# A change to a kernel

A Trainium2 kernel in raw Bass. Each change is traced through the code before it is run; then its result is given, and at the end why.

## The inputs

From the reference program:

~~~python
D_MODEL = 1024
BATCH = 1
SEQ = 256
DEPTH = 1
CHUNK = 64
Q_BLOCK = 128
N_MEM = 256
MIX_WIDTH = D_MODEL
FOX_WIDTH = MIX_WIDTH // 2
HGRN_WIDTH = MIX_WIDTH - FOX_WIDTH
FOX_HEAD_DIM = 64
FOX_HEADS = FOX_WIDTH // FOX_HEAD_DIM
HGRN_KEY_DIM = 128
HGRN_HEADS = HGRN_WIDTH // HGRN_KEY_DIM
HGRN_VAL_DIM = HGRN_WIDTH // HGRN_HEADS
X_HEADS = 4
X_HEAD_DIM = D_MODEL // X_HEADS
D_FF = 4 * D_MODEL
EPS = 1e-6
SPLITS = (FOX_WIDTH, FOX_WIDTH, FOX_WIDTH, FOX_HEADS, HGRN_WIDTH, HGRN_WIDTH, HGRN_WIDTH, HGRN_WIDTH)
IN_COLS = sum(SPLITS)
MEM_TOKENS = 256
N_MEM_HEADS = 4
DH_MEM = 128
MEM_WIDTH = N_MEM_HEADS * DH_MEM
N_DIFF_HEADS = 8
DH_DIFF = 64
DIFF_Q_WIDTH = N_DIFF_HEADS * 2 * DH_DIFF
DIFF_V_WIDTH = N_DIFF_HEADS * 2 * DH_DIFF
POOL_WINDOWS = (2, 4, 8, 16)
POOL_GROUPS = len(POOL_WINDOWS)
POOL_GROUP_WIDTH = 128
POOL_WIDTH = POOL_GROUPS * POOL_GROUP_WIDTH
N_BRANCHES = 3
D_FF_2 = 2816
CONV_WIDTH = 3
NORM_EPS = 1e-6
_drawn_inputs = setup_inputs
def setup_inputs(seed=0):
    out = dict(first_inputs(seed))
    for name, value in second_inputs(seed + 1).items():
        if name != "x":
            out[name + "_2"] = value
    return out
def setup_inputs(seed=0):
    import zlib
    import numpy as np
    out = dict(_drawn_inputs(seed))
    spreads = {}
    factors = {'norm_mix_g': 2.892,
     'hgrn_lb_logits': 8.0,
     'hgrn_norm_g': 5.323,
     'norm_x_g': 8.0,
     'norm_mem_g': 8.0,
     'lambda_q1_2': 64.0,
     'lambda_k1_2': 3.225,
     'lambda_q2_2': 22.04,
     'norm_mem_2': 8.0,
     'conv_b_2': 3.411,
     'norm_ff_g': 8.0,
     'lambda_k2_2': 8.0,
     'subln_g_2': 8.0,
     'pool_scale_2': 8.0}
    for name, (base, spread) in spreads.items():
        noise = np.random.default_rng([zlib.crc32(name.encode()), seed]).standard_normal(out[name].shape)
        drawn = base * np.exp(spread * noise) if base else spread * noise
        out[name] = __import__('jax').numpy.asarray(drawn.astype(out[name].dtype))
    for name, factor in factors.items():
        out[name] = (out[name] * factor).astype(out[name].dtype)
    return out
~~~

## The kernel

This version passes the check below. Parts that the changes do not touch are left out, as marked.

~~~python
from contextlib import ExitStack
import concourse.bass as bass
from concourse import mybir
F32 = mybir.dt.float32
F32R = mybir.dt.float32r
U32 = mybir.dt.uint32
BF16 = mybir.dt.bfloat16
ALU = mybir.AluOpType
ACT = mybir.ActivationFunctionType
AX = mybir.AxisListType.X
P = 128
D = 1024
KT = D // P
T = 256
TT = T // P
# ... lines 16 to 20 left out
NT2 = FF2 // P
RING = 3
SLAB = 2048
NEG = -1e30
EPS = 1e-6
# ... lines 26 to 30 left out
def plan(w):
    slabs, first = [], {}
    def cols(name, wt, c0, n, nk=8, c=256, evac="act", k0=0):
        first[name] = len(slabs)
# ... lines 35 to 38 left out
        first[name] = len(slabs)
# ... lines 40 to 44 left out
        first[name] = len(slabs)
# ... lines 46 to 83 left out
def two_blocks(nc, w, out):
# ... lines 85 to 88 left out
    slabs, first = plan(w)
    NS = len(slabs)
# ... lines 91 to 98 left out
    with ExitStack() as ctx:
        def sem(name):
            return ctx.enter_context(nc.semaphore(name))
# ... lines 102 to 106 left out
        whi = sb("whi", [P, RING, SLAB], F32R)
# ... lines 108 to 111 left out
        xn = sb("xn", [P, TT, D])
        junk = sb("junk", [P, 512], BF16)
        kmT = sb("kmT", [P, 4, T])
        vm = sb("vm", [P, TT, 512])
        ident = sb("ident", [P, P])
        cols = sb("cols", [P, 256])
        negF = sb("negF", [P, T], F32R)
        pick = sb("pick", [P, FOX_H], F32R)
        dg = sb("dg", [P, TT, P])
        ss = sb("ss", [P, 10, 2, 2])
        rs = sb("rs", [P, 10, 2])
        half_neg = sb("half_neg", [P, 16])
# ... lines 124 to 183 left out
        with ExitStack() as r5:
            gpost = sb("gpost", [P, D], at=r5)
            yhi = sb("yhi", [P, KT, T], F32R, at=r5)
            ylo = sb("ylo", [P, KT, T], F32R, at=r5)
            mixf = sb("mixf", [P, 512], at=r5)
            vhi = sb("vhi", [P, NT2, T], F32R, at=r5)
            vlo = sb("vlo", [P, NT2, T], F32R, at=r5)
# ... lines 191 to 193 left out
        tb = ctx.enter_context(nc.psum_tensor("tb", [P, 4, 512], F32))
        acc = ctx.enter_context(nc.psum_tensor("acc", [P, 2, TT, 512], F32))
        names = ["norm_mix_g", "norm_x_g", "norm_mem_g", "norm_ff_g", "norm_mix_pre_2", "norm_mem_2", "norm_ffn_pre_2"]
        C = {n: 8 * i + (8 if i else 0) for i, n in enumerate(names)}
        C["pool_scale_2"], C["lb"], C["hgrn_norm_g"], C["subln_g_2"], C["conv_b_2"] = 64, 8, 68, 69, 70
        C["final_norm_g"], C["conv_w_2"] = 114, 122
        NC0, NCW = 122, 132
        raw_landed = [sem(f"raw_landed{i}") for i in range(RING)]
        hi_ready, lo_ready, slab_done = sem("hi_ready"), sem("lo_ready"), sem("slab_done")
        act_emptied, dve_emptied = sem("act_emptied"), sem("dve_emptied")
        x_in = [sem(f"x_in{q}") for q in range(4)]
        first_rows_in, piece_hi, piece_lo = sem("first_rows_in"), sem("piece_hi"), sem("piece_lo")
        piece_in = {(r, p): sem(f"piece_in{r}_{p}") for r in range(RING) for p in range(3)}
        spread_made, spread_kept, x_scaled = sem("spread_made"), sem("spread_kept"), sem("x_scaled")
        rows_in, lam_in, bias_in, mem_in, mem2_in = (sem(n) for n in "rows_in lam_in bias_in mem_in mem2_in".split())
        pw_in, gfin_in, gpost_in, gpost2_in, stored = (sem(n) for n in "pw_in gfin_in gpost_in gpost2_in stored".split())
        act_link, dve_link, pool_link = sem("act_link"), sem("dve_link"), sem("pool_link")
        warm_ready = sem("warm_ready")
# ... lines 212 to 217 stand in the diff
        hg = sems("hg", "ln sf sq qs d e z prod merged out sq2 ss rs rec rd gsig gg kk")
        fx = sems("fx", "z l F")
        fox = sems("fox", "scores read max exp p pt ptc pv pvhi pvlo")
        cr = sems("cr", "scores max exp p pt ptc pv pvhi pvlo")
        df = sems("df", "scores read max exp p pt ptc pv o")
        me = sems("me", "scores max exp p pt ptc pv pvhi pvlo")
        ffn = sems("ffn", "sq hi lo")
        pl = sems("pl", "ready mm hi lo")
        lamx, oss, ors, gx, gates_ready, h_ready, post_made = (
            sem(n) for n in "lamx oss ors gx gates_ready h_ready post_made".split())
        mix = sems("mix", "f hi lo")
        cvs = sems("cvs", "base tap1 y gelu f hi lo")
        FILL, g0 = {}, 0
        BY_TILE = ("h4",)
# ... lines 232 to 234 left out
        NORM = {n: i for i, n in enumerate(["x", "mem", "mem2", "h1", "h2", "h3", "x2", "mix", "h4", "end"])}
        SRC = {n: 4 * i for i, n in enumerate(["h1", "h2", "x2", "h4", "end"])}
        SS = {n: 4 * i for i, n in enumerate(["x", "mem", "mem2", "h1", "h2", "h3", None, "mix", "h4", "end"])}
        RS = {n: 2 * i for i, n in enumerate(["x", "mem", "mem2", "h1", "h2", "h3", "mix", "h4", "end"])}
        DG = {n: 2 * i for i, n in enumerate(["mem", "mem2", "h4"])}
# ... lines 240 to 245 left out
        QUARTERS = [(t, c) for t in range(TT) for c in range(2)]
# ... lines 247 to 255 left out
        def wait_quarter(engine, n, q):
            if q < 3:
                engine.wait_ge(part_done, PARTS[n] + q + 1)
            else:
                engine.wait_ge(slab_done, n + 1)
        LEVELS = 9
        def slab(t, n, nk):
            return t[:, n % RING, :nk * slabs[n][3]].rearrange("p (k c) -> p k c", k=nk)
# ... lines 264 to 267 left out
        def low_slab(n, nk):
            return low(n).rearrange("p (k c) -> p k c", k=nk)
        def fill_steps(name):
            g0, n = FILL[name]
            if name not in BY_TILE:
                return [(g0 + g + 1, g, slice(0, T)) for g in range(n)]
            return [(g0 + 4 * t + g + 1, g, slice(t * P, t * P + P)) for t in range(TT) for g in range(4)]
        def fill_bank(name, g):
            b = BANKS[name][g % len(BANKS[name])]
            return tb[:, b, :] if b < 4 else acc[:, (b - 4) // 2, b % 2, :]
        def cross_bank(i):
# ... lines 279 to 284 stand in the diff
            w = slabs[n][2] * slabs[n][3] // PIECES[n]
            return slice(p * w, p * w + w)
        def turn_steps(name, q):
            t, c = BY_HALF[q]
            return [(FILL[name][0] + 2 * q + j + 1, 2 * c + j, turn_bank(2 * q + j), slice(t * P, t * P + P)) for j in range(2)]
        def turn_bank(step):
            return tb[:, 2 + step % 4, :] if step % 4 < 2 else acc[:, 0, step % 2, :]
        factor_r = dg[:, :, :].rearrange("p t c -> p (t c)")
        both_r = dg[:, :, :].rearrange("p (a t) c -> p a (t c)", a=1).broadcast_to([P, 2, T])
        def quarter(t, q, order=QUARTERS):
            tt, c = order[q]
            return t[:, tt, c * 512:c * 512 + 512]
# ... lines 297 to 299 left out
        START = {"x": 16, "rec": 32, "h1": 16, "h2": 16, "x2": 16, "a": 16, "h4": 16}
        def home(room, name):
            return room[:, START[name]:START[name] + KT * T].rearrange("p (k t) -> p k t", k=KT)
        XHI = {n: home(xhi_room, n) for n in START}
        XLO = {n: home(xlo_room, n) for n in START}
        block = ctx.enter_context(nc.Block())
        @block.sync
        def _(sp):
            def load(n, src=None, wait=None):
                if n >= RING:
                    sp.wait_ge(lo_ready, n - RING + 1 if wait is None else wait)
# ... lines 311 to 321 left out
            def loop(name, src, iters):
                n0 = first[name]
# ... lines 324 to 326 left out
            def load_x(q):
                t, c = QUARTERS[q]
                sp.dma_start(quarter(h, q), w["x"][t * P:t * P + P, c * 512:c * 512 + 512]).then_inc(x_in[q], 16)
            def load_piece(n, p):
# ... lines 331 to 336 left out
                sp.dma_start(slab(raw, n, nk)[:, k, :], ap[:, k, :]).then_inc(landed_at, 16)
# ... lines 338 to 346 left out
            for n in names[1:]:
                sp.dma_start(fs[C[n]:C[n] + 8, 0, 0:P], w[n].rearrange("a (k p) -> (a k) p", p=P)).then_inc(rows_in, 16)
# ... lines 349 to 360 left out
            for i, n in enumerate(("lambda_q1_2", "lambda_k1_2", "lambda_q2_2", "lambda_k2_2")):
                sp.dma_start(fpt[:, 0, 64 * i:64 * i + 64], w[n].broadcast_to([P, 64])).then_inc(lam_in, 16)
# ... lines 363 to 381 left out
        def _(pool):
# ... lines 383 to 402 left out
            def diagonal(name, t):
                if DG[name] and t == 0:
                    pool.wait_ge(fil["t"], sum(FILL[[m for m in DG if DG[m] == DG[name] - 2][0]]))
                k = NORM[name]
                pool.wait_ge(nrm["rs"], RS[name] + t + 1)
                pool.tensor_scalar(dg[:, t, :], ident[:, :], rs[:, k, t:t + 1], None, ALU.mult).then_inc(nrm["dg"], 1)
            def rms(name):
                k = NORM[name]
                for t in range(TT):
                    pool.wait_ge(nrm["ss"], SS[name] + 2 * t + 2)
                    link(pool.tensor_scalar(rs[:, k, t:t + 1], ss[:, k, t, 0:1], ss[:, k, t, 1:2], EPS, ALU.add, ALU.add))
                    pool.tensor_tensor(rs[:, k, t:t + 1], rs[:, k, t:t + 1], half_neg[:, 0:1], ALU.pow).then_inc(nrm["rs"], 1)
                    if name in DG:
                        diagonal(name, t)
            def scale_cross():
# ... lines 418 to 422 left out
                pool.tensor_scalar(rden[:, 0, 2:4], rs[:, k, :], -1.0, None, ALU.mult).then_inc(nrm["rs"], 2)
            def square_scale():
                k = NORM["h2"]
                pool.wait_ge(nrm["ss"], SS["h2"] + 4)
# ... lines 427 to 429 left out
                pool.tensor_tensor(rs[:, k, :], rs[:, k, :], rs[:, k, :], ALU.mult).then_inc(nrm["rs"], 2)
            def gain_fin():
                pool.wait_ge(gfin_in, 16)
                for q, (t, c) in enumerate(BY_HALF):
                    pool.wait_ge(nrm["src"], SRC["x2"] + q + 1)
                    pool.tensor_tensor(quarter(xn, q, BY_HALF), quarter(h, q, BY_HALF), gbc[:, c * 512:c * 512 + 512], ALU.mult)\
                        .then_inc(gained_fin, 1)
            def rms_twice(name):
                k = NORM[name]
                pool.wait_ge(nrm["ss"], SS[name] + 8)
# ... lines 440 to 448 left out
                pool.tensor_scalar(rden[:, 2, 2:4], both, -(P ** -0.5), None, ALU.mult).then_inc(nrm["rs"], 2)
# ... lines 450 to 456 left out
            pool.sem_inc(consts_ready, 1)
            pool.wait_ge(fil["t"], FILL["x"][0] + 4)
            pool.dma_start(xn[:, :, :], w["mem"].rearrange("(t p) c -> p t c", p=P)).then_inc(mem_in, 16)
# ... lines 460 to 470 left out
            pool.wait_ge(fil["t"], FILL["mem"][0] + 4)
            pool.dma_start(xn[:, :, :], w["mem_2"].rearrange("(t p) c -> p t c", p=P)).then_inc(mem2_in, 16)
# ... lines 473 to 485 left out
            pool.wait_ge(hg["ss"], 1)
            link(pool.tensor_scalar(small[:, 8:16], small[:, 0:8], 1.0 / P, EPS, ALU.mult, ALU.add))
            pool.tensor_tensor(small[:, 8:16], small[:, 8:16], half_neg[:, 0:8], ALU.pow).then_inc(hg["rs"], 1)
# ... lines 489 to 505 left out
            pool.sem_inc(consts_ready, 1)
            pool.wait_ge(dve_emptied, dve_evacs[first["up"] + 1])
            for g, win in enumerate(POOL_W):
# ... lines 509 to 511 left out
                    link(pool.tensor_tensor(dst[:, PAD:], src[:, PAD:], src[:, PAD - width:PAD + T - width], ALU.add))
                    src, width, b = dst, 2 * width, 1 - b
                n = win - 1
                dst = uw[:, b, :]
                pool.tensor_scalar(dst[:, PAD + n:], src[:, PAD + n:], 1.0 / win, 0.0, ALU.mult, ALU.add)
                link(pool.tensor_tensor(dst[:, PAD:PAD + n], src[:, PAD:PAD + n], rcnt[:, 0:n], ALU.mult))
                link(pool.tensor_tensor(upad[:, g, PAD:], dst[:, PAD:], upad[:, g, PAD:], ALU.subtract))
            pool.sem_inc(pl["ready"], 1)
            pool.wait_ge(oss, 1)
            link(pool.tensor_scalar(small[:, 32:48], small[:, 16:32], 1.0 / P, EPS, ALU.mult, ALU.add))
# ... lines 522 to 531 stand in the diff
                pe.matmul(o, a_hi, b_hi, start=start, stop=False)
                pe.matmul(o, a_hi, b_lo, start=False, stop=False)
                return pe.matmul(o, a_lo, b_hi, start=False, stop=stop)
            def split_ready(n, value=None):
                pe.wait_ge(hi_ready, n + 1 if value is None else value)
                pe.wait_ge(lo_ready, n + 1 if value is None else value)
            def emptied(n):
                if slabs[n][4] == "act":
                    pe.wait_ge(act_emptied, act_evacs[n])
                else:
                    pe.wait_ge(dve_emptied, dve_evacs[n])
            def t_slab(n, hi, lo, bank, value=None, fresh=None):
                split_ready(n, value)
                nk = slabs[n][2]
                a_hi, a_lo = slab(whi, n, nk), low_slab(n, nk)
                for c in range(slabs[n][3] // P):
                    o = tb[:, bank + c // 2, (c % 2) * T:(c % 2) * T + T]
                    for k in range(nk):
                        if fresh and c == 0 and k % 2 == 0:
                            pe.wait_ge(fil["lo"], sum(FILL[fresh]) - 3 + k // 2)
                        last = mm3(o, a_hi[:, k, c * P:(c + 1) * P], a_lo[:, k, c * P:(c + 1) * P],
                                   hi[:, k, :], lo[:, k, :], k == 0, k == nk - 1)
                last.then_inc(slab_done, 1)
            def half_slab(n, hi, lo, k0, pair):
                split_ready(n)
                b_hi, b_lo = slab(whi, n, 4), low_slab(n, 4)
                for t in range(TT):
                    o = acc[:, pair, t, :]
                    for k in range(4):
                        a = (k0 + k, slice(t * P, t * P + P))
                        last = mm3(o, hi[:, a[0], a[1]], lo[:, a[0], a[1]], b_hi[:, k, :], b_lo[:, k, :],
                                   k0 + k == 0, k0 + k == 7)
                last.then_inc(slab_done, 1)
            def row_slab(n, hi, lo, k0, nk_all):
                split_ready(n)
                b_hi, b_lo = slab(whi, n, 2), low_slab(n, 2)
                for t in range(TT):
                    for c in range(2):
                        o = acc[:, c, t, :]
                        for k in range(2):
                            a = slice(t * P, t * P + P)
                            last = mm3(o, hi[:, k0 + k, a], lo[:, k0 + k, a], b_hi[:, k, c * 512:c * 512 + 512],
                                       b_lo[:, k, c * 512:c * 512 + 512], k0 + k == 0, k0 + k == nk_all - 1)
# ... lines 575 to 580 stand in the diff
                        pe.wait_ge(fil["lo"], count - len(BANKS[name]))
                    o = fill_bank(name, g)
                    for k in range(2):
                        for t in range(TT):
                            last = pe.transpose(o[:, k * T + t * P:k * T + t * P + P],
                                                src[:, t, (g * 2 + k) * P:(g * 2 + k + 1) * P], ident[:, :])
                    last.then_inc(fil["t"], 1)
            def fill_norm(name, src):
                g0 = FILL[name][0]
                if g0:
                    pe.wait_ge(fil["lo"], g0)
                for t in range(TT):
                    pe.wait_ge(nrm["dg"], DG[name] + t + 1)
                    for g in range(4):
                        if name in BY_TILE and t:
                            pe.wait_ge(fil["lo"], g0 + g + 1)
                        for k in range(2):
                            f = 2 * g + k
                            last = pe.matmul(fill_bank(name, g)[:, k * T + t * P:k * T + t * P + P], src[:, t, f * P:f * P + P],
                                             dg[:, t, :], start=True, stop=True)
                        if name in BY_TILE or t:
                            last.then_inc(fil["t"], 1)
            def turn(name, q):
                pe.wait_ge(nrm["src"], SRC[name] + q + 1)
                if q >= 2:
                    pe.wait_ge(fil["lo"], FILL[name][0] + 2 * q - 2)
                t = BY_HALF[q][0]
                for _, g, bank, _ in turn_steps(name, q):
                    for k in range(2):
                        last = pe.transpose(bank[:, k * P:k * P + P], h[:, t, (2 * g + k) * P:(2 * g + k + 1) * P], ident[:, :])
                    last.then_inc(fil["t"], 1)
            def last_row_slab(name, hi, lo, k0=6):
                n = TURNED[name]
                split_ready(n)
                b_hi, b_lo = slab(whi, n, 2), low_slab(n, 2)
                for q, (t, c) in enumerate(BY_HALF):
# ... lines 617 to 619 left out
                    last.then_inc(part_done if q < 3 else slab_done, 1)
                    if q:
                        turn(name, q - 1)
            def first_slab(name, bank):
# ... lines 624 to 626 left out
                def half(c, half_k):
                    for k in range(4 * half_k, 4 * half_k + 4):
                        if c == 0 and k % 2 == 0:
                            pe.wait_ge(fil["lo"], FILL[name][0] + (3, 4, 7, 8)[k // 2])
# ... lines 631 to 638 left out
                half(1, 1).then_inc(slab_done, 1)
            def filled(name):
                g0, n = FILL[name]
                pe.wait_ge(fil["hi"], g0 + n)
                pe.wait_ge(fil["lo"], g0 + n)
            def keep_clock(n, bank=tb[:, 3, 0:P]):
                for _ in range(n):
                    pe.transpose(bank, ident[:, :], ident[:, :])
# ... lines 647 to 652 left out
            pe.transpose(acc[:, 0, 0, 0:16], fs[0:16, 0, 0:P], ident[0:16, 0:16]).then_inc(cols_t, 1)
            for g in range(4):
# ... lines 655 to 663 left out
                last.then_inc(fil["t"], 1)
            def piece_slab(n):
                nk, w = slabs[n][2], slabs[n][2] // PIECES[n]
                a_hi, a_lo, x_hi, x_lo = slab(whi, n, nk), low_slab(n, nk), XHI["x"], XLO["x"]
                for p in range(PIECES[n]):
# ... lines 669 to 673 left out
                    if n == 0:
                        pe.wait_ge(fil["lo"], p + 1)
# ... lines 676 to 679 left out
                last.then_inc(slab_done, 1)
# ... lines 681 to 888 left out
            def t_loop(name, iters, fresh):
                n0 = first[name]
# ... lines 891 to 898 left out
            n0 = first["w1"] + 1
# ... lines 900 to 1013 left out
            pe.wait_ge(gx, 1)
            pe.wait_ge(me["pvlo"], 4)
            fill_rows("a", xn)
            for j in range(2):
                emptied(first["pb"] + 1 - j)
                t_slab(first["mb"] + j, ohi, olo, 2 * j)
            filled("a")
            emptied(first["mb"])
            for j in range(4):
# ... lines 1023 to 1042 stand in the diff
            def link(ins):
                count[0] += 1
                ins.then_inc(act_link, 1)
                act.wait_ge(act_link, count[0])
            def hi(n, value=None):
                if n >= NS:
                    return
                if value is None:
                    act.wait_ge(raw_landed[n % RING], landed[n])
                    if n >= RING:
                        act.wait_ge(slab_done, n - RING + 1)
                else:
                    act.wait_ge(raw_landed[n % RING], value[0])
                    act.wait_ge(slab_done, value[1])
                m = slabs[n][2] * slabs[n][3]
                act.activation(whi[:, n % RING, :m], raw[:, n % RING, :m], ACT.Copy).then_inc(hi_ready, 1)
            def loop_hi(i, n):
                hi(n, (i * (landed[n] - landed[n - RING]) + landed[n], i * RING + (n - RING + 1)))
            def empty(n, out, func=ACT.Copy, src=None, **kw):
                act.wait_ge(slab_done, n + 1)
# ... lines 1063 to 1065 left out
            def sumsq(name, src, quarters=range(4), of=None, counted=None):
                k = NORM[name]
                for q in quarters:
                    if of is not None:
                        wait_quarter(act, of, q)
                    elif name in SRC:
                        act.wait_ge(nrm["src"], SRC[name] + q + 1)
                    count = SS[name] + q if counted is None else counted
                    if count:
                        act.wait_ge(nrm["ss"], count)
                    order = BY_HALF if name in TURNED else QUARTERS
                    t, c = order[q]
                    s = acc[:, c, t, :] if of is not None else quarter(src, q, order)
                    act.activation(junk[:, :], s, ACT.Square, scale=D ** -0.5, accum_out=ss[:, k, t, c:c + 1]).then_inc(nrm["ss"], 1)
            def fill(name, dst, gain, k0=0, shared=False):
                for count, g, cut in fill_steps(name):
                    act.wait_ge(fil["t"], count)
                    o = fill_bank(name, g).rearrange("p (k t) -> p k t", k=2)
                    for k in range(2):
                        kt = k0 + g * 2 + k
                        c = gain if shared else gain + kt
                        last = act.activation(dst[:, kt, cut], o[:, k, cut], ACT.Copy, scale=cols[:, c:c + 1])
                    last.then_inc(fil["hi"], 1)
            def turned(name, q, gain):
                for count, g, bank, cut in turn_steps(name, q):
                    act.wait_ge(fil["t"], count)
                    for k in range(2):
                        kt = 2 * g + k
                        last = act.activation(XHI[name][:, kt, cut], bank[:, k * P:k * P + P], ACT.Copy,
                                              scale=cols[:, gain + kt:gain + kt + 1])
                    last.then_inc(fil["hi"], 1)
# ... lines 1097 to 1100 left out
            def hi_piece(n, p):
                if n >= RING and p == 0:
                    act.wait_ge(slab_done, n - RING + 1)
# ... lines 1104 to 1107 left out
                cut = piece_cut(n, p)
                act.activation(whi[:, n % RING, cut], raw[:, n % RING, cut], ACT.Copy)\
                    .then_inc(hi_ready if p == PIECES[n] - 1 else piece_hi, 1)
            def turn_x(g):
                act.wait_ge(fil["t"], g + 1)
                for k in range(2):
                    kt = 2 * g + k
                    last = act.activation(XHI["x"][:, kt, :], fill_bank("x", g)[:, k * T:k * T + T], ACT.Copy,
                                          scale=cols[:, C["norm_mix_g"] + kt:C["norm_mix_g"] + kt + 1])
                last.then_inc(fil["hi"], 1)
            def empty_pair(n, one, two, scale=1.0):
                act.wait_ge(slab_done, n + 1)
                act.activation(one, tb[:, X_BANK[n], 0:T], ACT.Copy, scale=scale)
                act.activation(two, second_bank(n), ACT.Copy, scale=scale).then_inc(act_emptied, 1)
# ... lines 1122 to 1254 left out
            def cross_exp(i):
                act.wait_ge(cr["max"], i + 1)
                for t in range(TT):
                    o = cross_bank(i)[:, t * T:t * T + T]
                    last = act.activation(cs[:, i, t * T:t * T + T], o, ACT.Exp, bias=nmx[:, i, t:t + 1],
                                          scale=rs[:, NORM["h1"], t:t + 1], accum_out=den[:, i, t:t + 1])
# ... lines 1261 to 1305 left out
            n0 = first["w1"]
# ... lines 1307 to 1316 left out
            n0 = first["w2"]
# ... lines 1318 to 1322 left out
            def square_sum(k, src, q, made, value, place):
                t, c = BY_HALF[q]
                act.wait_ge(made, value)
                act.wait_ge(nrm["ss"], SS["h3"] + place)
                act.activation(junk[:, :], quarter(src, q, BY_HALF), ACT.Square, scale=D ** -0.5,
                               accum_out=ss[:, k, t, c:c + 1]).then_inc(nrm["ss"], 1)
# ... lines 1329 to 1339 left out
            act.activation(factor_r, acc[:, 1, 1, 0:T], ACT.Copy).then_inc(factor_kept, 1)
            for n in range(first["qd"] + 2, first["vd"]):
                hi(n + RING)
            for j in range(4):
                n = first["vd"] + j
                if j == 3:
                    act.wait_ge(slab_done, n + 1)
# ... lines 1347 to 1357 left out
            def diff_copy(i):
# ... lines 1359 to 1361 left out
                act.activation(dpt[:, :], acc[:, 0, 0, 0:384], ACT.Copy).then_inc(df["ptc"], 1)
# ... lines 1363 to 1373 left out
            def mem_copy(i):
# ... lines 1375 to 1377 left out
                act.activation(mpt[:, :], acc[:, 1, 1, :], ACT.Copy).then_inc(me["ptc"], 1)
            def mem_hi(i):
                act.wait_ge(me["pv"], i + 1)
                act.activation(ohi[:, i, :], acc[:, 0, 1, 0:T], ACT.Copy).then_inc(me["pvhi"], 1)
            for i in range(14):
                n = first["qm"] + i
                if i < 2:
                    empty(n, qmT[:, 2 * i:2 * i + 2, :], ACT.Copy, tbank(n)).then_inc(act_emptied, 1)
# ... lines 1386 to 1398 left out
                if i >= 10:
                    s = gates[:, 4 * (i - 10):4 * (i - 9), :]
                    act.wait_ge(dve_emptied, dve_evacs[first["ga"] + 7])
                    act.activation(s, s, ACT.Sigmoid)
                    s = gates[:, 2 * i - 4:2 * i - 2, :]
                    act.wait_ge(dve_emptied, dve_evacs[n])
                    act.activation(s, s, ACT.Sigmoid).then_inc(gates_ready, 1)
                if i == 2:
                    act.wait_ge(pl["mm"], 1)
                    for g in range(4):
                        c = C["pool_scale_2"] + g
                        last = act.activation(phi[:, g, :], acc[:, 1, g // 2, (g % 2) * T:(g % 2) * T + T], ACT.Copy, scale=cols[:, c:c + 1])
                    last.then_inc(pl["hi"], 1)
            hi(first["pb"] + RING)
            fill("a", XHI["a"], C["subln_g_2"], shared=True)
            hi(first["pb"] + 1 + RING)
            for j in range(2):
                hi(first["mb"] + j + RING)
            def mix_hi(j):
                act.wait_ge(mix["f"], j + 1)
                act.activation(yhi[:, 2 * j:2 * j + 2, :], mixf[:, :], ACT.Copy).then_inc(mix["hi"], 1)
            for j in range(4):
                hi(first["ab"] + j + RING)
# ... lines 1422 to 1430 stand in the diff
                act.wait_ge(slab_done, done)
                for g in range(2):
                    a = C["conv_w_2"] + 2 * 44 + g * NT2
                    c = C["conv_b_2"] + g * NT2
                    last = act.activation(cy[:, b, g, :], tb[:, b, g * T:g * T + T], ACT.Identity,
                                          scale=cols[:, bass.ds(j + a, 1)], bias=cols[:, bass.ds(j + c, 1)])
                last.then_inc(cvs["base"], 1)
            def conv_gelu(b, k):
                act.wait_ge(cvs["y"], k)
                act.activation(cg[:, :], cy[:, b, 0, :], ACT.Gelu_apprx_tanh).then_inc(cvs["gelu"], 1)
            def conv_hi(j, k):
                act.wait_ge(cvs["f"], k)
                act.activation(vhi[:, bass.ds(j, 1), :], cf[:, :], ACT.Copy).then_inc(cvs["hi"], 1)
            n0 = first["cv"]
            act.activation(small[:, 0:1], half_neg[:, 0:1], ACT.Gelu_apprx_tanh)
            conv_base(0, n0 + 1, 0)
            hi(n0 + RING)
            with act.Fori(0, 7) as i:
                for u in range(RING):
                    conv_base((u + 1) % RING, i * RING + (n0 + u + 2), i * RING + (u + 1))
                    conv_gelu(u, i * RING + (u + 1))
                    loop_hi(i, n0 + u + 1 + RING)
                    conv_hi(i * RING + u, i * RING + (u + 1))
            conv_gelu(0, 22)
# ... lines 1455 to 1461 stand in the diff
            act.wait_ge(stored, 64)
        @block.vector
        def _(dve):
            count = [0]
            def link(ins):
                count[0] += 1
                ins.then_inc(dve_link, 1)
                dve.wait_ge(dve_link, count[0])
            def lo(n, value=None):
                if n >= NS:
                    return
                dve.wait_ge(hi_ready, n + 1 if value is None else value)
                m = slabs[n][2] * slabs[n][3]
                dve.tensor_tensor(low(n), raw[:, n % RING, :m], whi[:, n % RING, :m].bitcast(F32),
                                  ALU.subtract).then_inc(lo_ready, 1)
            def loop_lo(i, n):
                lo(n, i * RING + (n + 1))
            def fill(name, dst_hi, dst, gain, k0=0, shared=False):
                for count, g, cut in fill_steps(name):
                    dve.wait_ge(fil["hi"], count)
                    o = fill_bank(name, g).rearrange("p (k t) -> p k t", k=2)
                    for k in range(2):
                        kt = k0 + g * 2 + k
                        c = gain if shared else gain + kt
                        last = dve.scalar_tensor_tensor(dst[:, kt, cut], o[:, k, cut], cols[:, c:c + 1],
                                                        dst_hi[:, kt, cut].bitcast(F32), ALU.mult, ALU.subtract)
                    last.then_inc(fil["lo"], 1)
            def tbank(n):
                return tb[:, n % 2, :]
            def turned(name, q, gain):
                for count, g, bank, cut in turn_steps(name, q):
                    dve.wait_ge(fil["hi"], count)
# ... lines 1494 to 1498 left out
                    last.then_inc(fil["lo"], 1)
            def residual(name, gain, scale=None):
                def add(q):
# ... lines 1502 to 1504 left out
                    if scale is None:
                        dve.tensor_tensor(hq, acc[:, c, t, :], hq, ALU.add).then_inc(nrm["src"], 1)
                    else:
                        dve.scalar_tensor_tensor(hq, acc[:, c, t, :], scale[:, t:t + 1], hq, ALU.mult, ALU.add)\
                            .then_inc(nrm["src"], 1)
# ... lines 1510 to 1515 left out
                dve.wait_ge(nrm["src"], SRC[name] + 4)
                dve.sem_inc(dve_emptied, 1)
# ... lines 1518 to 1522 left out
            dve.tensor_copy(cols[:, 0:16], acc[:, 0, 0, 0:16]).then_inc(cols_ready, 1)
            dve.wait_ge(cols_ready, 1)
            dve.tensor_tensor(small[:, 48:52], cols[:, C["lb"]:C["lb"] + 4], cols[:, C["lb"] + 4:C["lb"] + 8],
                              ALU.subtract).then_inc(lb_ready, 1)
            def lo_piece(n, p):
                last = p == PIECES[n] - 1
                dve.wait_ge(hi_ready if last else piece_hi, n + 1 if last else pieces_before[n] + p + 1)
                cut = piece_cut(n, p)
                dve.tensor_tensor(low(n)[:, cut], raw[:, n % RING, cut], whi[:, n % RING, cut].bitcast(F32), ALU.subtract)\
                    .then_inc(lo_ready if last else piece_lo, 1)
            def turn_x(g):
                dve.wait_ge(fil["hi"], g + 1)
# ... lines 1535 to 1539 left out
                last.then_inc(fil["lo"], 1)
# ... lines 1541 to 1553 left out
            dve.tensor_copy(cols[:, 16:NC0 + NCW], tb[:, 3, 16:NC0 + NCW]).then_inc(cols_ready, 1)
# ... lines 1555 to 1767 left out
                dve.tensor_tensor(dst, sq[:, :], src_hi.bitcast(F32), ALU.subtract).then_inc(ffn["lo"], 1)
                dve.wait_ge(ffn["lo"], k)
            n0 = first["w1"]
# ... lines 1771 to 1781 left out
            n0 = first["w2"]
# ... lines 1783 to 1899 left out
            def times_gate(n, bank, g, width):
                dve.wait_ge(slab_done, n + 1)
# ... lines 1902 to 1905 left out
                dve.sem_inc(dve_emptied, 1)
# ... lines 1907 to 1911 left out
            for j in range(2):
                times_gate(first["mb"] + j, 2 * j, 16 + 4 * j, 1024)
                lo(first["mb"] + j + RING)
                a, b = slice((8 + 4 * j) * T, (12 + 4 * j) * T), slice((16 + 4 * j) * T, (20 + 4 * j) * T)
                link(dve.tensor_tensor(gt[:, a], gt[:, a], gt[:, b], ALU.add))
            for j in range(4):
                times_gate(first["ab"] + j, j % 2, 2 * j, 512)
                a, b = slice(2 * j * T, (2 * j + 2) * T), slice((8 + 2 * j) * T, (10 + 2 * j) * T)
                dve.tensor_tensor(mixf[:, :], gt[:, a], gt[:, b], ALU.add).then_inc(mix["f"], 1)
                lo(first["ab"] + j + RING)
                dve.wait_ge(mix["hi"], j + 1)
                dve.tensor_tensor(ylo[:, 2 * j:2 * j + 2, :], mixf[:, :].rearrange("p (k t) -> p k t", k=2),
# ... lines 1924 to 1954 stand in the diff
            def conv_taps(b, j, k):
                dve.wait_ge(cvs["base"], k)
                for g in range(2):
                    c = C["conv_w_2"] + 44 + g * NT2
                    last = dve.scalar_tensor_tensor(cy[:, b, g, 1:], tb[:, b, g * T:g * T + T - 1],
                                                    cols[:, bass.ds(j + c, 1)], cy[:, b, g, 1:], ALU.mult, ALU.add)
                last.then_inc(cvs["tap1"], 1)
                dve.wait_ge(cvs["tap1"], k)
                for g in range(2):
                    c = C["conv_w_2"] + g * NT2
                    last = dve.scalar_tensor_tensor(cy[:, b, g, 2:], tb[:, b, g * T:g * T + T - 2],
                                                    cols[:, bass.ds(j + c, 1)], cy[:, b, g, 2:], ALU.mult, ALU.add)
                last.then_inc(cvs["y"], 1)
            def conv_product(b, k):
                dve.wait_ge(cvs["gelu"], k)
                dve.tensor_tensor(cf[:, :], cg[:, :], cy[:, b, 1, :], ALU.mult).then_inc(cvs["f"], 1)
            def conv_lo(j, k):
                dve.wait_ge(cvs["hi"], k)
                s = bass.ds(j, 1)
                dve.tensor_tensor(vlo[:, s, :], cf[:, :].rearrange("p (a t) -> p a t", a=1), vhi[:, s, :].bitcast(F32),
                                  ALU.subtract).then_inc(cvs["lo"], 1)
                dve.wait_ge(cvs["lo"], k)
            conv_taps(0, 0, 1)
            dve.wait_ge(cvs["y"], 1)
            dve.sem_inc(dve_emptied, 1)
            lo(n0 + RING)
            with dve.Fori(0, 6) as i:
                for u in range(RING):
                    conv_taps((u + 1) % RING, i * RING + (u + 1), i * RING + (u + 2))
                    conv_product(u, i * RING + (u + 1))
                    dve.wait_ge(cvs["y"], i * RING + (u + 2))
                    dve.sem_inc(dve_emptied, 1)
                    loop_lo(i, n0 + u + 1 + RING)
                    conv_lo(i * RING + u, i * RING + (u + 1))
            for j in range(18, 21):
                conv_taps((j + 1) % RING, j + 1, j + 2)
                conv_product(j % RING, j + 1)
                dve.wait_ge(cvs["y"], j + 2)
                dve.sem_inc(dve_emptied, 1)
                lo(n0 + j + 1 + RING)
                conv_lo(j, j + 1)
            conv_product(0, 22)
# ... lines 1997 to 2003 stand in the diff
         "pool_w_2", "pool_scale_2", "w_pool_branch_2", "norm_mem_2", "w_mem_kv_2", "w_mem_branch_2", "w_out_2",
         "norm_mix_post_2", "norm_ffn_pre_2", "w_up_2", "conv_w_2", "conv_b_2", "w_down_2", "norm_ffn_post_2"]
def kernel(**inputs):
    import numpy as np
    import concourse.bacc as bacc
    from concourse import mybir as _mybir
    from concourse.bass_utils import run_bass_kernel_spmd
    nc = bacc.Bacc("TRN2", target_bir_lowering=False, num_devices=1)
    arrays, w = {}, {}
# ... lines 2013 to 2019 left out
~~~

## The check

Each version is built for the chip and then run in the instruction-level simulator with its race detector on. The run must end, and the outputs must be finite and agree with the reference within bounds. A version can fail by a data race, a semaphore race, a deadlock, NaN or inf, wrong values, a read of memory that it has not written, or a refusal by the build. The simulator fills memory that was never written with NaN and refuses most reads of bytes that still belong to an earlier tile. The race detector takes semaphore waits and drains, with what follows from them, as order. Queue order serves between TensorE's matmuls and transposes, except in the row-tile case below; on another engine it does not order a compute instruction's write after an earlier compute instruction's read, whatever the distance. It also counts as data races, when nothing orders them, two engines on one PSUM bank and 32-partition quadrant, reads included; two matmuls from different row tiles of one tiling mode into one bank and quadrant; and two Pool instructions in which different Q7 cores both read or both write the same 16 partitions, the cores being counted from each operand's start partition. A wait on an engine's compute instruction covers its earlier compute instructions. Most reads of SBUF or PSUM bytes last written under another tensor's name are refused, padding included.

## Change 1, to the kernel above

~~~diff
--- before.py
+++ after.py
@@ -212,6 +212,7 @@
         consts_ready, cols_t, cols_ready, lam_ready, lb_ready = (
             sem(n) for n in "consts_ready cols_t cols_ready lam_ready lb_ready".split())
         nrm = sems("nrm", "src ss rs dg")
+        tail_sum, tail_rs = sem("tail_sum"), sem("tail_rs")
         part_done, gained_fin, factor_made, factor_kept = (
             sem(n) for n in "part_done gained_fin factor_made factor_kept".split())
         fil = sems("fil", "t hi lo")
@@ -279,6 +280,18 @@
             return acc[:, 0, i, :] if i < 2 else tb[:, i, :]
         def cross_pt_bank(i):
             return acc[:, 1, i, :] if i < 2 else tb[:, (first["xq"] + i) % 2, :]
+        TAIL = {s: i + 1 for i, s in enumerate([("mix", 0), ("h4", 0), ("mix", 1), ("h4", 1), ("end", 0), ("end", 1)])}
+        TAIL_SS = {s: SS["mix"] + i + 1 for i, s in enumerate(
+            [("mix", 0), ("mix", 1), ("h4", 0), ("h4", 1), ("mix", 2), ("mix", 3), ("h4", 2), ("h4", 3),
+             ("end", 0), ("end", 1), ("end", 2), ("end", 3)])}
+        def h4_part(t, g):
+            if t == 0:
+                bank, s = tb[:, g // 2, :], (g % 2) * T
+            else:
+                bank, s = acc[:, g // 2, 0, :] if g % 2 else tb[:, 2 + g // 2, :], 0
+            return bank[:, s:s + T].rearrange("p (k t) -> p k t", k=2)
+        def h4_turned(t, g):
+            return FILL["h4"][0] + (4 + g + 1 if t else g - g % 2 + 2)
         def second_bank(n):
             return acc[:, X_BANK[n] // 2, X_BANK[n] % 2, 0:T]
         def piece_cut(n, p):
@@ -522,10 +535,12 @@
             pool.tensor_tensor(small[:, 32:48], small[:, 32:48], half_neg[:, :], ALU.pow).then_inc(ors, 1)
             pool.wait_ge(df["scores"], 8)
             pool.dma_start(gpost[:, :], w["norm_mix_post_2"].broadcast_to([P, D])).then_inc(gpost_in, 16)
-            rms("mix")
-            rms("h4")
-            pool.dma_start(gpost[:, :], w["norm_ffn_post_2"].broadcast_to([P, D])).then_inc(gpost2_in, 16)
-            rms("end")
+            for s in TAIL:
+                if s == ("end", 0):
+                    pool.dma_start(gpost[:, :], w["norm_ffn_post_2"].broadcast_to([P, D])).then_inc(gpost2_in, 16)
+                r = rs[:, NORM[s[0]], s[1]:s[1] + 1]
+                pool.wait_ge(tail_sum, TAIL[s])
+                pool.tensor_tensor(r, r, half_neg[:, 0:1], ALU.pow).then_inc(tail_rs, 1)
         @block.tensor
         def _(pe):
             def mm3(o, a_hi, a_lo, b_hi, b_lo, start, stop):
@@ -575,6 +590,22 @@
                         if n in PARTS and (t, c) != (1, 1):
                             last.then_inc(part_done, 1)
                 last.then_inc(slab_done, 1)
+            def tile_slabs(n0, hi, lo, k0):
+                for t in range(TT):
+                    for n in (n0, n0 + 1):
+                        if t == 0:
+                            split_ready(n)
+                        b_hi, b_lo, kn = slab(whi, n, 2), low_slab(n, 2), k0 + 2 * (n - n0)
+                        for c in range(2):
+                            w = slice(c * 512, c * 512 + 512)
+                            for k in range(2):
+                                a = slice(t * P, t * P + P)
+                                last = mm3(acc[:, c, t, :], hi[:, kn + k, a], lo[:, kn + k, a], b_hi[:, k, w], b_lo[:, k, w],
+                                           False, n > n0 and k == 1)
+                            if n > n0 and (t, c) != (1, 1):
+                                last.then_inc(part_done, 1)
+                        if t:
+                            last.then_inc(slab_done, 1)
             def fill_rows(name, src):
                 for count, g, _ in fill_steps(name):
                     if g >= len(BANKS[name]):
@@ -1023,20 +1054,31 @@
                 if j >= 2:
                     emptied(first["ab"] + j - 2)
                 t_slab(first["ab"] + j, XHI["a"], XLO["a"], j % 2)
-            for j in range(4):
+            for j in range(2):
                 pe.wait_ge(mix["lo"], j + 1)
                 row_slab(first["w3"] + j, yhi, ylo, 2 * j, 8)
+            pe.wait_ge(mix["lo"], 4)
+            tile_slabs(first["w3"] + 2, yhi, ylo, 4)
             emptied(first["ab"] + 3)
-            keep_clock(46)
-            fill_norm("h4", h)
+            for t in range(TT):
+                if t:
+                    keep_clock(27, acc[:, 0, 0, 0:P])
+                pe.wait_ge(nrm["dg"], DG["h4"] + t + 1)
+                for g in range(4):
+                    for k in range(2):
+                        last = pe.matmul(h4_part(t, g)[:, k, :], h[:, t, (2 * g + k) * P:(2 * g + k + 1) * P], dg[:, t, :],
+                                         start=True, stop=True)
+                    last.then_inc(fil["t"], 1)
             t_loop("cv", 7, "h4")
             n = first["cv"] + 21
             pe.wait_ge(dve_emptied, dve_evacs[n - RING])
             t_slab(n, XHI["h4"], XLO["h4"], 0)
             pe.wait_ge(dve_emptied, dve_evacs[first["w3"] + 3])
-            for j in range(NT2 // 2):
+            for j in range(NT2 // 2 - 2):
                 pe.wait_ge(cvs["lo"], 2 * j + 2)
                 row_slab(first["wd"] + j, vhi, vlo, 2 * j, NT2)
+            pe.wait_ge(cvs["lo"], NT2)
+            tile_slabs(NS - 2, vhi, vlo, NT2 - 4)
         @block.scalar
         def _(act):
             count = [0]
@@ -1422,9 +1464,32 @@
                 mix_hi(j)
             for j in range(2):
                 hi(first["w3"] + j + RING)
-            sumsq("mix", acc, of=first["w3"] + 3)
-            sumsq("h4", h)
-            fill("h4", XHI["h4"], C["norm_ffn_pre_2"])
+            def h4_hi(t, pairs):
+                for g in pairs:
+                    act.wait_ge(fil["t"], h4_turned(t, g))
+                    for k in range(2):
+                        c = C["norm_ffn_pre_2"] + 2 * g + k
+                        last = act.activation(XHI["h4"][:, 2 * g + k, t * P:t * P + P], h4_part(t, g)[:, k, :], ACT.Copy,
+                                              scale=cols[:, c:c + 1])
+                    last.then_inc(fil["hi"], 1)
+            def tail_sums(name, src, of=None):
+                for q in src:
+                    if of is not None:
+                        wait_quarter(act, of, q)
+                    else:
+                        act.wait_ge(nrm["src"], SRC[name] + q + 1)
+                    act.wait_ge(nrm["ss"], TAIL_SS[name, q] - 1)
+                    t, c = QUARTERS[q]
+                    s = quarter(h, q) if of is None else acc[:, c, t, :]
+                    act.activation(junk[:, :], s, ACT.Square, scale=D ** -0.5, accum_out=ss[:, NORM[name], t, c:c + 1])\
+                        .then_inc(nrm["ss"], 1)
+            tail_sums("mix", (0, 1), of=first["w3"] + 3)
+            tail_sums("h4", (0, 1))
+            tail_sums("mix", (2, 3), of=first["w3"] + 3)
+            h4_hi(0, (0, 1))
+            tail_sums("h4", (2, 3))
+            h4_hi(0, (2, 3))
+            h4_hi(1, range(4))
             for j in (2, 3):
                 hi(first["w3"] + j + RING)
             def conv_base(b, done, j):
@@ -1455,7 +1520,7 @@
             conv_hi(21, 22)
             for j in range(NT2 // 2):
                 hi(first["wd"] + j + RING)
-            sumsq("end", acc, of=NS - 1)
+            tail_sums("end", range(4), of=NS - 1)
             for q, (t, c) in enumerate(QUARTERS):
                 act.wait_ge(nrm["src"], SRC["end"] + q + 1)
                 act.dma_start(out[0, t * P:t * P + P, c * 512:c * 512 + 512], quarter(h, q)).then_inc(stored, 16)
@@ -1924,31 +1989,53 @@
                                   yhi[:, 2 * j:2 * j + 2, :].bitcast(F32), ALU.subtract).then_inc(mix["lo"], 1)
             for j in range(2):
                 lo(first["w3"] + j + RING)
-            def post_norm(name, to, gain_in):
-                k, made = NORM[name], 4 if name == "end" else 0
-                def gained(q):
-                    dve.wait_ge(nrm["ss"], SS[name] + q + 1)
-                    t, c = QUARTERS[q]
-                    dve.tensor_tensor(quarter(xn, q), acc[:, c, t, :], gpost[:, c * 512:c * 512 + 512], ALU.mult)\
-                        .then_inc(post_made, 1)
-                def added(t):
-                    dve.wait_ge(nrm["rs"], RS[name] + t + 1)
-                    for q in (2 * t, 2 * t + 1):
-                        dve.wait_ge(post_made, made + q + 1)
-                        dve.scalar_tensor_tensor(quarter(h, q), quarter(xn, q), rs[:, k, t:t + 1], quarter(h, q), ALU.mult, ALU.add)\
-                            .then_inc(nrm["src"], 1)
-                dve.wait_ge(gain_in, 16)
-                for q in range(3):
-                    gained(q)
-                added(0)
-                gained(3)
-                dve.wait_ge(post_made, made + 4)
-                dve.sem_inc(dve_emptied, 1)
-                added(1)
+            def gained(name, q):
+                dve.wait_ge(nrm["ss"], TAIL_SS[name, q])
+                t, c = QUARTERS[q]
+                dve.tensor_tensor(acc[:, c, t, :], acc[:, c, t, :], gpost[:, c * 512:c * 512 + 512], ALU.mult)\
+                    .then_inc(post_made, 1)
+            def summed(name, t):
+                k = NORM[name]
+                dve.wait_ge(nrm["ss"], TAIL_SS[name, 2 * t + 1])
+                dve.tensor_scalar(rs[:, k, t:t + 1], ss[:, k, t, 0:1], ss[:, k, t, 1:2], EPS, ALU.add, ALU.add).then_inc(tail_sum, 1)
+            def added(name, t):
+                dve.wait_ge(tail_rs, TAIL[name, t])
+                for q in (2 * t, 2 * t + 1):
+                    dve.wait_ge(post_made, q + 1 + (4 if name == "end" else 0))
+                    dve.scalar_tensor_tensor(quarter(h, q), acc[:, QUARTERS[q][1], t, :], rs[:, NORM[name], t:t + 1], quarter(h, q),
+                                             ALU.mult, ALU.add).then_inc(nrm["src"], 1)
+            def diagonal(t):
+                dve.wait_ge(tail_rs, TAIL["h4", t])
+                dve.tensor_scalar(dg[:, t, :], ident[:, :], rs[:, NORM["h4"], t:t + 1], None, ALU.mult).then_inc(nrm["dg"], 1)
+            def h4_lo(t, pairs):
+                for g in pairs:
+                    dve.wait_ge(fil["hi"], h4_turned(t, g))
+                    for k in range(2):
+                        c, cut = C["norm_ffn_pre_2"] + 2 * g + k, slice(t * P, t * P + P)
+                        last = dve.scalar_tensor_tensor(XLO["h4"][:, 2 * g + k, cut], h4_part(t, g)[:, k, :], cols[:, c:c + 1],
+                                                        XHI["h4"][:, 2 * g + k, cut].bitcast(F32), ALU.mult, ALU.subtract)
+                    last.then_inc(fil["lo"], 1)
             dve.wait_ge(fil["t"], FILL["a"][0] + 4)
             dve.wait_ge(h_ready, 1)
-            post_norm("mix", "h4", gpost_in)
-            fill("h4", XHI["h4"], XLO["h4"], C["norm_ffn_pre_2"])
+            dve.wait_ge(gpost_in, 16)
+            gained("mix", 0)
+            gained("mix", 1)
+            summed("mix", 0)
+            added("mix", 0)
+            summed("h4", 0)
+            diagonal(0)
+            gained("mix", 2)
+            summed("mix", 1)
+            gained("mix", 3)
+            added("mix", 1)
+            dve.wait_ge(nrm["src"], SRC["h4"] + 4)
+            dve.sem_inc(dve_emptied, 1)
+            h4_lo(0, (0, 1))
+            summed("h4", 1)
+            h4_lo(0, (2,))
+            diagonal(1)
+            h4_lo(0, (3,))
+            h4_lo(1, range(4))
             for j in (2, 3):
                 lo(first["w3"] + j + RING)
             n0 = first["cv"]
@@ -1997,7 +2084,15 @@
             conv_lo(21, 22)
             for j in range(NT2 // 2):
                 lo(first["wd"] + j + RING)
-            post_norm("end", "end", gpost2_in)
+            dve.wait_ge(gpost2_in, 16)
+            gained("end", 0)
+            gained("end", 1)
+            summed("end", 0)
+            added("end", 0)
+            gained("end", 2)
+            summed("end", 1)
+            gained("end", 3)
+            added("end", 1)
 NAMES = ["x", "mem", "norm_mix_g", "w_in", "fox_f_bias", "hgrn_lb_logits", "hgrn_norm_g", "w_out", "norm_x_g",
          "norm_mem_g", "w_xq", "w_xkv", "w_xo", "norm_ff_g", "w1", "w2", "final_norm_g", "mem_2", "norm_mix_pre_2",
          "w_in_2", "lambda_q1_2", "lambda_k1_2", "lambda_q2_2", "lambda_k2_2", "subln_g_2", "w_attn_branch_2",
~~~

### Trace

1. Hunks in order.
 - Two semaphores, `tail_sum` and `tail_rs`.
 - Helper maps `TAIL`, `TAIL_SS`, `h4_part` (banks tb0 to tb3, acc[0,0], acc[1,0]) and `h4_turned`.
 - Pool: three `rms` calls become six pows; the `gpost` reload sits before ("end", 0).
 - PE: `tile_slabs` runs the last two slabs of w3 and wd tile by tile (acc, `part_done`, `slab_done`).
 - PE: the h4 fill is written out, with `keep_clock(27, acc[:, 0, 0, 0:P])`.
 - ACT: `h4_hi` and `tail_sums` replace `sumsq` and `fill`.
 - DVE: `gained` works in place in acc and `added` reads it there; `summed`, `diagonal` and `h4_lo` are new; the "end" copy loses its `dve_emptied` increment.

2. Does `tile_slabs` count correctly? For w3, n0 = w3+2 and k0 = 4, so kn = 4, then 6. With t=0, n=w3+3 raises `part_done` after c=0 and c=1. With t=1, n=w3+2 raises `slab_done`; n=w3+3 raises `part_done` at c=0 and `slab_done` at the end. That is three parts and two slabs, in the order `wait_quarter` needs: q 0, 1, 2 on parts, q 3 on `slab_done`. For wd, NT2=22: nine row slabs cover k 0..17 and the two tiled ones 18..21.

3. Every matmul there has start False. Row slabs 0 and 1 of w3 (0 to 8 of wd) wrote the same four whole banks, the very first with `k0 + k == 0` as start. Per the Trainium skill's PSUM page, a matmul without `first_mm` adds where the bit is set; nobody starts another group in those banks in between. The sums are complete.

4. Can both slabs be ready together in a ring of three? `hi(w3+3)` waits for `slab_done` of slab w3, and is issued in ACT's `for j in range(2)` before `tail_sums`. `hi(w3+4)` waits for slab w3+1, a row slab finished earlier. `mix["lo"]` at 4 needs only ab work. Nothing there waits on `tile_slabs`. Slab w3+2's weights are overwritten only after its `slab_done`, which follows its t=1 use.

5. Sum-of-squares numbers. SS["mix"]=28, so mix 0,1 → 29,30; h4 0,1 → 31,32; mix 2,3 → 33,34; h4 2,3 → 35,36; end → 37..40. ACT calls `tail_sums` in just that order, each waiting for the value before, which also orders the `junk` writes.

6. Do ACT, DVE, Pool and PE wait in a ring? DVE: gained 0 and 1 (ss 29, 30), `summed` gives tail_sum 1, Pool gives tail_rs 1, `added` gives src 13 and 14. ACT then makes ss 31 and 32; DVE `summed("h4", 0)` gives tail_sum 2, Pool tail_rs 2, `diagonal(0)` dg 5. ACT mix 2, 3 need only PE. DVE gained 2, tail_sum 3, gained 3, added gives src 15, 16. ACT meanwhile waits fil t base+2, which PE reaches after dg 5, then makes ss 35, 36. DVE's `h4_lo(0, (0, 1))` needs hi base+2, already issued ahead of ss 35. `summed("h4", 1)` gives 4, `h4_lo(0, (2,))` needs hi base+4 from ACT, `diagonal(1)` needs tail_rs 4. No cycle appears, and the Pool order in `TAIL` matches DVE's.

7. PSUM banks of the h4 fill. For t=0, g 0,1 share tb0 and g 2,3 share tb1; `h4_turned` gives base+2, +2, +4, +4, so ACT reads after PE has finished the bank, and DVE waits for the same count of hi, after ACT has finished it. For t=1 the banks are tb2, acc[0,0], tb3, acc[1,0], one per g, with counts base+5..8. No pair of engines is left on one bank.

8. Is acc[0,0] free when `keep_clock` writes it? PE waited for dg 5, from DVE's `diagonal(0)`, which lies behind `added("mix", 0)`, the last reader of acc[0,0] and acc[1,0]; ACT's squares there precede ss 30. DVE's later gained 2 and 3 touch acc[c,1], other banks. tb0 and tb1 come free with `emptied(first["ab"] + 3)`; tb2 and tb3 held mb's second slab, which DVE consumed before that.

9. Loop entry: `fresh` waits lo ≥ base+5 at k=0, then 6, 7, 8. Order of `h4_lo` is the four of t=0, then four of t=1, so k 0,1 are complete in both tiles at +5, and tb0's readers are finished. wd rewrites acc after `dve_evacs[first["w3"] + 3]`; the increment follows src 16, and the t=1 h4 reads of acc[0,0] and acc[1,0] ended by lo base+8.

10. Writers that moved. dg is now written by DVE: its PE readers for mem2 lie before `FILL["a"][0] + 4`, which DVE waits for, and DVE's own earlier reads are covered through tail_rs, since Pool waited on a later DVE instruction. The dg semaphore's Pool increments were consumed by PE before that point, so value 5 can come only from DVE. rs is written by DVE, then powed by Pool after tail_sum, then read by DVE after tail_rs.

11. Is `gpost` overwritten too early? The DMA is issued after the Pool's wait for tail_sum 4, which is `summed("h4", 1)` on DVE, after gained mix 3. All four reads are covered. DVE waits `gpost2_in` before the end.

12. Operands. `gained` has one PSUM input and `gpost` from SBUF, fp32 out to PSUM; `added` likewise takes acc and h. The Trainium skill allows VectorE one PSUM tensor input and 4-byte writes. Pool touches only SBUF. `post_made` runs 1..4 and 5..8 as its waits expect, so each in-place result is complete before `added` reads it. The missing last `dve_emptied` increment has no printed waiter. Values are the same formula with fewer copies.

13. XHI["a"] and XHI["h4"] share one room; ACT writes h4 only after fil t from PE, behind the ab slabs that read "a". At the end, PE may still be on acc[1,1] while DVE works on acc[c,0]; banks differ.

14. Weighing: no fault was met. The riskiest new access is PE's `keep_clock` and h4 writes into acc[0,0] during the tail, closed by `pe.wait_ge(nrm["dg"], DG["h4"] + t + 1)`, which covers `added("mix", 0)`. Residual doubt lies in left-out lines such as `PARTS` and `t_loop`. The forecast is a pass.

Verdict before the run: it passes the check (chance of passing: 88 in 100).

### Result

The version passed the check. It also gave the right result on a Trainium2 chip.

## Why change 1 passed

A near version failed with a data race:

~~~text
PsumBankConflict: PSUM bank conflict (core 0): Activation READ(tb) and the earlier PE WRITE(tb) both use PSUM bank 0, partitions 0-31, and nothing orders them: the earlier instruction is PE instruction #4725 and engine Activation is only synchronized with PE instructions through #4723.
Prior Instruction I-5357 :  PE Matmult out=[dt.float32@tb_set+384:[[2048, 128], [1, 128]]] in=[dt.float32@dg_set:[[256, 128], [1, 128]], dt.float32@h_set+384:[[2048, 128], [1, 128]]] start_tensor_calc=True stop_tensor_calc=True tile_size=(128, 128) tile_position=(0, 0)  update:S[fil_t]++1
[cut]
~~~

From that version to this one:

~~~diff
--- before.py
+++ after.py
@@ -286,5 +286,11 @@
              ("end", 0), ("end", 1), ("end", 2), ("end", 3)])}
         def h4_part(t, g):
-            return tb[:, 2 * t + g // 2, (g % 2) * T:(g % 2) * T + T].rearrange("p (k t) -> p k t", k=2)
+            if t == 0:
+                bank, s = tb[:, g // 2, :], (g % 2) * T
+            else:
+                bank, s = acc[:, g // 2, 0, :] if g % 2 else tb[:, 2 + g // 2, :], 0
+            return bank[:, s:s + T].rearrange("p (k t) -> p k t", k=2)
+        def h4_turned(t, g):
+            return FILL["h4"][0] + (4 + g + 1 if t else g - g % 2 + 2)
         def second_bank(n):
             return acc[:, X_BANK[n] // 2, X_BANK[n] % 2, 0:T]
@@ -1461,5 +1467,5 @@
             def h4_hi(t, pairs):
                 for g in pairs:
-                    act.wait_ge(fil["t"], FILL["h4"][0] + 4 * t + g + 1)
+                    act.wait_ge(fil["t"], h4_turned(t, g))
                     for k in range(2):
                         c = C["norm_ffn_pre_2"] + 2 * g + k
@@ -2004,5 +2010,5 @@
             def h4_lo(t, pairs):
                 for g in pairs:
-                    dve.wait_ge(fil["hi"], FILL["h4"][0] + 4 * t + g + 1)
+                    dve.wait_ge(fil["hi"], h4_turned(t, g))
                     for k in range(2):
                         c, cut = C["norm_ffn_pre_2"] + 2 * g + k, slice(t * P, t * P + P)
~~~

The easiest place to break is the h4 fill, where two groups share one PSUM bank. For t=0, `h4_part` gives g=0 and g=1 columns 0 to 255 and 256 to 511 of `tb` bank 0, and g=2 and g=3 share bank 1. PE increments `fil["t"]` once per group.

The near version waited for `FILL["h4"][0] + 4 * t + g + 1`. After g=0's increment ACT could read bank 0 while PE still wrote g=1. The message shows this: the write at `tb_set+384`, with `h_set+384`, is g=1, k=1, while ACT is ordered only through #4723, likely g=0's last matmul. Disjoint columns do not help. The check counts two engines on one bank and quadrant, reads included, and the PSUM page says the same of the chip.

Here `h4_turned` returns `g - g % 2 + 2` for t=0, so the waits are base+2, +2, +4, +4: PE has finished the bank before ACT reads. DVE waits for the same counts of `fil["hi"]`, so ACT has finished too. For t=1 each group has its own bank (tb2, acc[0,0], tb3, acc[1,0]), so base+5 to +8 suffices. The two acc banks are free because PE first waits for dg 5, which DVE issues after `added("mix", 0)`.

The trace in hindsight. Step 7 decided it: it paired the shared banks with the counts +2, +2, +4, +4 and gave t=1 one bank per group, exactly what the near version lacked. Step 8 closed the two acc banks that t=1 uses. Step 14 ranked those acc writes as riskiest; the near run shows the t=0 sharing as a place that did break. Step 9 rested on the left-out body of `t_loop` and the left-out `FILL` table, step 10 on the left-out earlier users of `dg`, and step 12 on there being no unprinted waiter for the removed `dve_emptied` increment. The pass settles the doubt over `PARTS` and `t_loop` for this check, and the chip run gave the right result.

To carry over. When a change lets another engine read a PSUM fill group by group, map each group to its bank and quadrant, and check that a reader's wait covers every group the writer puts there without first waiting for that reader, not just the group read.
